# A change to a kernel

A Trainium2 kernel in Tile. Each change is traced through the code before it is run; then its result is given, and at the end why.

## The inputs

From the reference program:

~~~python
D_MODEL = 1024
BATCH = 1
SEQ = 256
DEPTH = 1
POOL_WINDOWS = (2, 4, 8, 16)
POOL_GROUPS = len(POOL_WINDOWS)
POOL_WIDTH = D_MODEL // 2
POOL_GROUP_DIM = POOL_WIDTH // POOL_GROUPS
ATTN_HEADS = 8
HEAD_DIM = 64
ATTN_WIDTH = ATTN_HEADS * HEAD_DIM
MOBA_BLOCK = 256
MOBA_TOPK = 3
MOBA_Q_CHUNK = 64
ROPE_THETA = 500000.0
ROT_DIM = HEAD_DIM // 4
N_BRANCHES = 2
IN_PROJ_WIDTH = POOL_WIDTH + 3 * ATTN_WIDTH + N_BRANCHES * D_MODEL
PEER_HEADS = 8
PEER_NKEYS = 128
PEER_EXPERTS = PEER_NKEYS * PEER_NKEYS
PEER_QDIM = 256
PEER_HALF = PEER_QDIM // 2
PEER_TOPK = 16
PEER_TOKEN_CHUNK = 128
EPS = 1e-6
NEG = -1e30
CHUNK = 64
N_HEADS_A = 8
N_HEADS_B = 8
D_A = N_HEADS_A * HEAD_DIM
D_B = N_HEADS_B * HEAD_DIM
D_MIX = D_A + D_B
N_LEFT_CHUNKS = 8
BAND_CHUNKS = N_LEFT_CHUNKS + 1
REL_CLIP = 128
Q_BLOCK = 128
D_FF = 2816
CONV_WIDTH = 3
LN_EPS = 1e-5
DEEPNORM_ALPHA = (2.0 * DEPTH) ** 0.25
DEEPNORM_BETA = (8.0 * DEPTH) ** -0.25
PROJ_COLS = 3 * D_A + N_HEADS_A + 3 * D_B
def setup_inputs(seed=0):
    out = dict(first_inputs(seed))
    for name, value in second_inputs(seed + 1).items():
        if name != "x":
            out[name + "_2"] = value
    return out
def setup_inputs(seed=0):
    import zlib
    import numpy as np
    out = dict(_drawn_inputs(seed))
    spreads = {}
    factors = {'b_ada': 4.549,
     'norm_mix_g': 8.0,
     'pool_scale': 3.049,
     'norm_ffn_g': 18.483,
     'norm_final_g': 2.731,
     'b_forget_2': 37.784,
     'rel_bias_2': 3.541,
     'ln1_b_2': 2.828,
     'conv_b_2': 6.493,
     'ln2_b_2': 2.839}
    for name, (base, spread) in spreads.items():
        noise = np.random.default_rng([zlib.crc32(name.encode()), seed]).standard_normal(out[name].shape)
        drawn = base * np.exp(spread * noise) if base else spread * noise
        out[name] = __import__('jax').numpy.asarray(drawn.astype(out[name].dtype))
    for name, factor in factors.items():
        out[name] = (out[name] * factor).astype(out[name].dtype)
    return out
~~~

## The kernel

This version passes the check below. Parts that the changes do not touch are left out, as marked.

~~~python
from contextlib import ExitStack
import concourse.bass as bass
import concourse.tile as tile
from concourse import mybir
from concourse._compat import with_exitstack
F32 = mybir.dt.float32
F32R = mybir.dt.float32r
I32 = mybir.dt.int32
U32 = mybir.dt.uint32
AF = mybir.ActivationFunctionType
OP = mybir.AluOpType
AX = mybir.AxisListType
T, D = 256, 1024
KC = D // 128
NKEY = 128
NH, K = 8, 16
BIG = 1e30
EPS = 1e-6
LN_EPS = 1e-5
ALPHA = 2.0 ** 0.25
D_FF = 2816
FC = D_FF // 128
class Weights:
    def __init__(self, nc, pool, blocks, raw_ahead, split_ahead):
        self.nc, self.pool, self.blocks = nc, pool, blocks
        self.raw_ahead, self.split_ahead = raw_ahead, split_ahead
        self.raw, self.parts, self.ring, self.n_raw, self.n_split = {}, {}, set(), 0, 0
        self.elsewhere = set()
        self.limit, self.queue = len(blocks), nc.sync
    def _tile(self, i, tag, dt, bufs):
        a, b = self.blocks[i][1]
        t = self.pool.tile([128, 1056], dt, tag=tag, name=tag, bufs=bufs)
        return t[:, :a * b].rearrange("p (a b) -> p a b", a=a)
    def _split(self, i):
        raw = self.raw[i]
        if not self.blocks[i][2]:
            self.parts[i] = raw
            return
        hi = self._tile(i, "hi", F32R, self.split_ahead)
        lo = self._tile(i, "lo", F32R, self.split_ahead)
        self.nc.scalar.copy(hi, raw)
        self.nc.vector.tensor_tensor(lo, raw, hi.bitcast(F32), op=OP.subtract)
        self.parts[i] = (hi, lo)
        self.ring.discard(i)
    def place(self, i, t):
        a, b = self.blocks[i][1]
        self.raw[i] = t[:, :a * b].rearrange("p (a b) -> p a b", a=a)
        self.queue.dma_start(self.raw[i], self.blocks[i][0])
    def prefetch(self, upto=None):
        upto = min(len(self.blocks) if upto is None else upto, self.limit)
        while self.n_raw < upto and (self.n_raw in self.elsewhere or len(self.ring) < self.raw_ahead):
            i = self.n_raw
            if i not in self.elsewhere:
                self.raw[i] = self._tile(i, "raw", F32, self.raw_ahead)
                self.queue.dma_start(self.raw[i], self.blocks[i][0])
                self.ring.add(i)
            self.n_raw += 1
    def ensure(self, first, upto):
        self.ring = {i for i in self.ring if i >= first}
        self.prefetch()
        while self.n_split < min(upto, self.n_raw):
            self._split(self.n_split)
            self.n_split += 1
            self.prefetch()
    def get(self, i, ahead=None):
        self.ensure(i, i + (ahead or self.split_ahead))
        return self.parts.pop(i)
class Steps:
    def __init__(self, *gens):
        self.gens = list(gens)
    def run(self, n=1):
        for _ in range(n):
            while self.gens:
                try:
                    next(self.gens[0])
                    break
                except StopIteration:
                    self.gens.pop(0)
    def drain(self):
        while self.gens:
            self.run()
@with_exitstack
def fused_blocks_kernel(ctx: ExitStack, tc: tile.TileContext, a, out: bass.AP):
    nc = tc.nc
    ctx.enter_context(tc.manual_schedule())
    const = ctx.enter_context(tc.tile_pool(name="const", bufs=1))
    big = ctx.enter_context(tc.tile_pool(name="big", bufs=1))
    wpool = ctx.enter_context(tc.tile_pool(name="wpool", bufs=1))
    ps = ctx.enter_context(tc.tile_pool(name="ps", bufs=1, space=bass.MemoryType.PSUM))
    def slot(tag, name, dt=F32):
        return big.tile([128, 2064 if tag in "CD" else 2048], dt, tag=tag, name=name)[:, 0:2048]
    def slot3(tag, name, a_, dt=F32):
        return slot(tag, name, dt).rearrange("p (a b) -> p a b", a=a_)
    mm_pool = []
    def open_mm():
        mm_es = ExitStack()
        mm_pool[:] = [mm_es, mm_es.enter_context(tc.tile_pool(name="mm", bufs=2, space=bass.MemoryType.PSUM))]
    def close_mm():
        mm_pool[0].close()
    def mm_tile():
        return mm_pool[1].tile([128, 512], F32, tag="mm", name="mm")
    def aux_tile(name="aux"):
        return ps.tile([128, 512], F32, tag="aux", name=name, bufs=2)
    def mm3(o, lh, ll, rh, rl, first, last):
        nc.tensor.matmul(o, lh, rh, start=first, stop=False)
        nc.tensor.matmul(o, lh, rl, start=False, stop=False)
        nc.tensor.matmul(o, ll, rh, start=False, stop=last)
    def keep_clock(o, x, n):
        for _ in range(n):
            nc.tensor.matmul(o, x[:, 0, 0:128], x[:, 0:2, :], start=True, stop=True)
    def split(hi, lo, src):
        nc.scalar.copy(hi, src)
        nc.vector.tensor_tensor(lo, src, hi.bitcast(F32), op=OP.subtract)
    blocks, W = [], {}
    def block(src, shape, do_split=True):
        blocks.append((src, shape, do_split))
        return len(blocks) - 1
    def cols(key, w, c0, n):
        src = w[:, c0:c0 + n].rearrange("(k p) f -> p k f", p=128)
        W[key] = [block(src[:, k:k + 4], (4, n)) for k in range(0, w.shape[0] // 128, 4)]
    def add_dot(n):
        W["dot", n] = block(a["w_ada_t"][n * 128:(n + 1) * 128].rearrange("p (o f) -> p o f", o=1), (1, 1024), False)
    def add_ada(g, kc, half):
        c0 = g * 2048 + half * 1024
        W["ada", g, kc, half] = block(a["w_ada"][0][kc * 128:(kc + 1) * 128, c0:c0 + 1024]
                                      .rearrange("p (o f) -> p o f", o=2), (2, 512), False)
    def in_block(j, g):
        src = a["w_in"][0][g * 512:(g + 1) * 512, j * 256:(j + 1) * 256].rearrange("(k p) f -> p k f", p=128)
        W.setdefault(("in", j), []).append(block(src, (4, 256)))
    FIRST, ADA_STEPS = (2, 3, 4, 5, 6, 7), (2, 2)
    for g in range(2):
        for kc in range(4 * g, 4 * g + 4):
            add_dot(8 + kc)
            add_dot(kc)
        for j in FIRST:
            in_block(j, g)
    later = [(g, kc, half) for g in (1, 2) for kc in range(KC) for half in range(2)]
    for j in (0, 1, 8, 9, 10, 11, 12, 13, 14, 15):
        for g in range(2):
            in_block(j, g)
            for _ in range(min(ADA_STEPS[g], len(later))):
                add_ada(*later.pop(0))
    for j in range(4):
# ... lines 144 to 150 left out
    for c0 in in2_order:
# ... lines 152 to 164 left out
    ws = Weights(nc, wpool, blocks, 7, 6)
    wq_blocks = [i for j in range(8) for i in W["wq", j]]
    WQ_SLOTS = {"G": 4, "K": 14, "J": 6, "I": 2}
    IN_SLOTS = {'A': [(0, 0), (0, 1)]}
    ws.elsewhere = {wq_blocks[first + n] for first in WQ_SLOTS.values() for n in range(2)}
    ws.elsewhere |= {W["in", j][g] for slot_blocks in IN_SLOTS.values() for j, g in slot_blocks}
    def place(tag):
        first = WQ_SLOTS[tag]
        t = slot3(tag, "wq" + tag, 2)
        for n in range(2):
            ws.place(wq_blocks[first + n], t[:, n])
    side, ada_side = [Steps()], [Steps()]
    def ends(outs, i, kc, n):
        return kc == 0 and i == 0, kc == n - 1 and i == len(outs) - 1
    def token_major(key, acts, outs, steps=(1, 1), shared=True, evac=None):
        n = len(W[key]) * 4
        for g, i in enumerate(W[key]):
# ... lines 182 to 191 left out
            side[0].run(steps[g])
    def feature_major(key, acts, outs, steps=(1, 1), evac=None):
        n = len(W[key]) * 4
        for g, i in enumerate(W[key]):
            w = ws.get(i)
            for f, o in enumerate(outs):
                fs = slice(f * 128, (f + 1) * 128)
                for k in range(4):
                    kc = 4 * g + k
                    h, l = acts(kc)
                    mm3(o, w[0][:, k, fs], w[1][:, k, fs], h, l, *ends(outs, f, kc, n))
            if evac and i == W[key][-1]:
                evac()
            ada_side[0].run(ADA_STEPS[g])
            side[0].run(steps[g])
    def parts(hi, lo):
        return lambda kc: (hi[:, kc, :], lo[:, kc, :])
    def halves(o):
        return [o[:, 0:256], o[:, 256:512]]
    def pair3(o):
        return o.rearrange("p (c t) -> p c t", c=2)
    c_col = const.tile([128, 2, KC], F32, name="c_col")
    nc.sync.dma_start(c_col[:, 0], a["c_t"])
    ada_buf = slot3("A", "ada_buf", 2)
    c_all, ada_out = ada_buf[:, 0], ada_buf[:, 1]
    nc.sync.dma_start(c_all, a["c"].to_broadcast([128, D]))
    xT = slot3("B", "xT", KC)
    nc.sync.dma_start(xT, a["x_t"])
    vcol = const.tile([128, 76], F32, name="vcol")
    nc.sync.dma_start(vcol, a["cols1"])
    ws.prefetch(6)
    ident = const.tile([128, 128], F32, name="ident")
    nc.scalar.dma_start(ident, a["ident"])
    es = ExitStack()
    tmp = es.enter_context(tc.tile_pool(name="tmp1", bufs=2))
    pp = es.enter_context(tc.tile_pool(name="pp1", bufs=1, space=bass.MemoryType.PSUM))
    open_mm()
    ones = const.tile([128, 128], F32, name="ones")
    nc.vector.memset(ones, 1.0)
    eps_t = const.tile([128, 2], F32, name="eps_t")
    nc.vector.memset(eps_t[:, 0:1], EPS)
    nc.vector.memset(eps_t[:, 1:2], LN_EPS)
    nc.scalar.activation(ada_out, c_all, AF.Sigmoid)
    nc.vector.tensor_tensor(c_all, c_all, ada_out, op=OP.mult)
    nc.scalar.activation(c_col[:, 1], c_col[:, 0], AF.Sigmoid)
    G_MIX, P_SCALE, G_FFN, G_FIN = 48, 56, 60, 68
    modc = const.tile([128, 48], F32, name="modc")
    def square_sums(o, sq, dcs):
        for dc in dcs:
            for t in range(2):
                nc.tensor.matmul(o[:, t:t + 1], sq[:, dc, t * 128:(t + 1) * 128], ones[:, 0:1],
                                 start=dc == 0 and t == 0, stop=dc == KC - 1 and t == 1)
    def rstd_rows(o, rstd):
        nc.scalar.activation(rstd, o[:, 0:2], AF.Sqrt, bias=eps_t[:, 0:1], scale=1.0 / D)
        nc.vector.reciprocal(rstd, rstd)
        rows = o[:, 128:384]
        for t in range(2):
            nc.tensor.matmul(rows[:, t * 128:(t + 1) * 128], rstd[:, t:t + 1].to_broadcast([128, 128]), ident,
                             start=t == 0, stop=t == 1)
        return rows
    def softmax(tmp, neg):
        mn = tmp.tile([128, 2], F32, tag="mn", name="mn")
        sm = tmp.tile([128, 2], F32, tag="sm", name="sm")
        p = tmp.tile([128, 384], F32, tag="p", name="p", bufs=3)
# ... lines 256 to 265 left out
    def attention(pp, tmp, qT, kT, v, logits, y_hi, y_lo, heads=range(8), y_bufs=1):
        p, pts, yp = {}, {}, {}
        for i in range(8 + 3):
            if 0 <= i - 2 < 8:
                h = heads[i - 2]
                pt = pp.tile([128, 512], F32, tag="s", name="pt", bufs=2)[:, 0:384]
                for n in range(3):
                    nc.tensor.transpose(pt[:, n * 128:(n + 1) * 128], p[h][:, n * 128:(n + 1) * 128], ident)
                pts[h] = tmp.tile([128, 384], F32, tag="pts", name="pts")
                nc.scalar.copy(pts[h], pt)
            if 0 <= i - 3 < 8:
                h = heads[i - 3]
                c, b = h // 2, 64 * (h % 2)
                if b == 0:
                    yp[c] = pp.tile([128, 256], F32, tag="y", name="yp", bufs=y_bufs)
# ... lines 281 to 287 left out
            if i < 8:
                h = heads[i]
                c, b = h // 2, 64 * (h % 2)
                sc = pp.tile([128, 512], F32, tag="s", name="sc", bufs=2)[:, 0:384]
                q, k = qT[b:b + 64, c, :], kT[b:b + 64, c, :]
                for n, (o, qs, ks) in enumerate(((sc[:, 0:128], q[:, 0:128], k[:, 0:128]),
                                                 (sc[:, 128:384], q[:, 128:256], k))):
                    nc.tensor.matmul(o, qs, ks, start=True, stop=logits.add is None)
                    if logits.add:
                        logits.add(h, o, n)
                neg = tmp.tile([128, 384], F32, tag="neg", name="neg")
                logits.finish(h, neg, sc)
                p[h] = softmax(tmp, neg)
            yield
    sq = slot3("E", "sq", KC)
    rstd = const.tile([128, 2], F32, name="rstd")
    nc.scalar.activation(sq, xT, AF.Square)
    xn = slot3("F", "xn", KC)
    def mod_dot(n):
        w = ws.get(W["dot", n], 1)
        nc.vector.scalar_tensor_tensor(ada_out, w[:, 0], 1.0, c_all, op0=OP.mult, op1=OP.mult, accum_out=modc[:, n:n + 1])
    mod_row = {}
    def modulation():
        for g in (1, 2):
            mp = pp.tile([128, 512], F32, tag="o", name="mp")
            for kc in range(KC):
                for half in range(2):
                    w = ws.get(W["ada", g, kc, half])
                    for n in range(2):
                        j = 2 * half + n
                        nc.tensor.matmul(mp[32 * j:32 * j + 32, :], c_rep[:, kc, :], w[:, n, :],
                                         start=kc == 0, stop=kc == KC - 1, tile_position=(0, 32 * j))
                    if (kc, half) == (KC - 1, 1):
                        mod_row[g] = tmp.tile([128, 512], F32, tag="modrow", name="modrow", bufs=1)
# ... lines 322 to 325 left out
    def mod_columns(g):
        mt = aux_tile("mt")
        for b in range(4):
            nc.tensor.transpose(mt[:, b * 128:(b + 1) * 128], mod_row[g][:, b * 128:(b + 1) * 128], ident)
        v = mt.rearrange("p (b j r) -> p j b r", b=4, j=4)[:, :, :, 0]
        s = slice(16 * g, 16 * g + 16)
        nc.vector.tensor_tensor(modc[:, s].rearrange("p (j b) -> p j b", j=4), v,
                                vcol[:, s].rearrange("p (j b) -> p j b", j=4), op=OP.add)
    A1 = const.tile([128, KC], F32, name="A1")
    def subtract(lo, full, hi):
        nc.vector.tensor_tensor(lo, full, hi.bitcast(F32), op=OP.subtract)
    def affine_split(his, los, fulls, srcs, scales, biases, between=None):
        last = None
        for hi, lo, f, src, scale, bias in zip(his, los, fulls, srcs, scales, biases):
            nc.scalar.activation(hi, src, AF.Identity, bias=bias, scale=scale)
            nc.vector.tensor_scalar(f, src, scale, bias, op0=OP.mult, op1=OP.add)
            if last:
                subtract(*last)
            last = (lo, f, hi)
            if between:
                next(between, None)
        subtract(*last)
    def blocks_of(t):
        return [t[:, kc, :] for kc in range(KC)]
    def columns(t, c0=0):
        return [t[:, c0 + kc:c0 + kc + 1] for kc in range(KC)]
    hh, hl = slot3("C", "hh", KC, F32R), slot3("D", "hl", KC, F32R)
    full = (tmp.tile([128, 256], F32, tag="mtmp", name="mtmp", bufs=2) for _ in range(KC))
    qk = slot3("G", "qk", 8)
    qT, kT = qk[:, 0:4, :], qk[:, 4:8, :]
    uv = slot3("H", "uv", 4)
    utok, vtok = uv[:, 0:2, :], uv[:, 2:4, :]
    h_parts = parts(hh, hl)
    first_ps = [mm_tile(), mm_tile()] + [pp.tile([128, 512], F32, tag=tag, name="first_ps", bufs=bufs)
                                         for tag, bufs in (("o", 1), ("y", 1), ("s", 2), ("s", 2))]
    raws, turned = slot3("E", "qk_raw", 4), slot3("F", "qk_turned", 4)
    def turn(n):
        for i, k in ((0, 8), (8, 0)):
            dst, src = (t[:, n:n + 2].rearrange("(b p) j f -> b p j f", b=2) for t in (turned, raws))
            eng = (nc.gpsimd, nc.scalar)[i // 8]
            for b in range(2):
                eng.dma_start(dst[b, i:i + 8], src[b, k:k + 8])
    def rope(n):
        t, dst = pair3(turned[:, n]), qk[:, 2 * n:2 * n + 2, :]
        nc.vector.tensor_tensor(t, t, cs[:, 1:2, :].to_broadcast([128, 2, 256]), op=OP.mult)
        nc.vector.tensor_tensor(dst, pair3(raws[:, n]), cs[:, 0:1, :].to_broadcast([128, 2, 256]), op=OP.mult)
        nc.vector.tensor_tensor(dst, dst, t, op=OP.add)
    for g in range(2):
        ks = slice(4 * g, 4 * g + 4)
        for kc in range(4 * g, 4 * g + 4):
            mod_dot(8 + kc)
            mod_dot(kc)
            if kc == 2:
                sq_ps = aux_tile()
                square_sums(sq_ps, sq, range(KC))
                rs = rstd_rows(sq_ps, rstd)
            if kc in (3, 4):
                nc.vector.tensor_tensor(xn[:, ks], xT[:, ks], rs[:, None, :].to_broadcast([128, 4, 256]), op=OP.mult)
        for c0 in (4 * g, 8 + 4 * g):
            nc.vector.tensor_tensor(modc[:, c0:c0 + 4], modc[:, c0:c0 + 4], vcol[:, c0:c0 + 4], op=OP.add)
        nc.vector.scalar_tensor_tensor(A1[:, ks], modc[:, 8 + 4 * g:12 + 4 * g], 1.0,
                                       vcol[:, G_MIX + 4 * g:G_MIX + 4 * g + 4], op0=OP.add, op1=OP.mult)
        if g == 1:
            for tag, slot_blocks in IN_SLOTS.items():
                t = slot3(tag, "w_in" + tag, 2)
                for n, (j, half) in enumerate(slot_blocks):
                    ws.place(W["in", j][half], t[:, n])
        affine_split(blocks_of(hh)[ks], blocks_of(hl)[ks], full, blocks_of(xn)[ks], columns(A1)[ks], columns(modc)[ks],
                     (ws.ensure(W["in", FIRST[0]][g], W["in", FIRST[0]][g] + n) for n in (0, 0, 1, 1)))
        if g == 0:
            rope_c = slot("J", "rope_c")
            cs = rope_c[:, 0:512].rearrange("p (a b) -> p a b", a=2)
            nc.scalar.dma_start(cs, a["rope"])
        if g == 1:
            nc.gpsimd.memset(turned, 0.0)
            nc.vector.tensor_tensor(c_col[:, 0], c_col[:, 0], c_col[:, 1], op=OP.mult)
            c_rep = tmp.tile([128, KC, 32], F32, name="c_rep", bufs=1)
            nc.vector.tensor_copy(c_rep, c_col[:, 0, :, None].to_broadcast([128, KC, 32]))
        for j, o in zip(FIRST, first_ps):
            w = ws.get(W["in", j][g])
            for i, oi in enumerate(halves(o)):
                for k in range(4):
                    kc = 4 * g + k
                    h, l = h_parts(kc)
                    if j < 6:
                        fs = slice(i * 128, (i + 1) * 128)
                        mm3(oi, w[0][:, k, fs], w[1][:, k, fs], h, l, *ends(halves(o), i, kc, KC))
                    else:
                        ts = slice(i * 128, (i + 1) * 128)
                        mm3(oi, h[:, ts], l[:, ts], w[0][:, k, :], w[1][:, k, :], *ends(halves(o), i, kc, KC))
            if g == 0 and j == FIRST[-1]:
                keep_clock(aux_tile(), hh, 14)
            if g == 1:
                if j in (5, 7):
                    for n in range(2):
                        rope(j - 5 + n)
                if j < 6:
                    nc.scalar.activation(raws[:, j - 2], o, AF.Copy, scale=-0.125 if j < 4 else 1.0)
                    if j in (3, 5):
                        turn(j - 3)
                else:
                    nc.scalar.copy(vtok[:, :, (j - 6) * 256:(j - 5) * 256], pair3(o))
    cmask = const.tile([128, 384], F32, name="cmask")
    nc.sync.dma_start(cmask, a["cmask"])
    pool_c = slot("K", "pool_c")
    band, pw = (pool_c[:, c].rearrange("p (g f) -> p g f", g=4) for c in (slice(0, 1536), slice(1536, 2048)))
    nc.sync.dma_start(band, a["band"])
    nc.sync.dma_start(pw, a["pool_w"][0].rearrange("g i o -> i g o"))
    keyT = slot3("L", "keyT", 16)
    nc.sync.dma_start(keyT, a["keys_t"])
    ada_side[0] = Steps(modulation())
    def token_block(j, dst):
        o = mm_tile()
        token_major(("in", j), h_parts, halves(o))
        c0 = (j % 2) * 256
        nc.scalar.copy(dst[:, :, c0:c0 + 256], pair3(o))
    class CausalLogits:
        add = None
        @staticmethod
        def finish(h, neg, sc):
            nc.vector.tensor_tensor(neg, sc, cmask, op=OP.add)
    def two_parts(tag, name):
        t = slot3(tag, name, 8, F32R)
        return t[:, 0:4, :], t[:, 4:8, :]
    yh, yl = two_parts("I", "y_moba")
    poh, pol = two_parts("J", "y_pool")
    def pool_steps():
        df = {}
        for i in range(5):
            if i > 0:
# ... lines 456 to 458 left out
                m = tmp.tile([128, 256], F32, tag="pm", name="pm")
                nc.scalar.activation(m, o[:, :256], AF.Copy, scale=vcol[:, P_SCALE + g:P_SCALE + g + 1])
                split(poh[:, g, :], pol[:, g, :], m)
            if i < 4:
# ... lines 463 to 466 left out
                df[i] = tmp.tile([128, 256], F32, tag="df", name="df")
# ... lines 468 to 476 left out
        def evac():
            if j == 11:
                nc.scalar.activation(gate[0][:, 0:6], gate[0][:, 0:6], AF.Sigmoid)
            nc.scalar.activation(gate[b][:, fc:fc + 2, :], pair3(o), AF.Copy if j < 11 else AF.Sigmoid)
        feature_major(("in", j), h_parts, halves(o), evac=evac)
    side[0].drain()
    warm = const.tile([128, 1], F32, name="warm")
    nc.scalar.activation(warm, eps_t[:, 0:1], AF.Sqrt)
    mh, ml = slot3("H", "mh", KC, F32R), slot3("A", "ml", KC, F32R)
    for j in range(4):
        m = []
        for n, (key, y) in enumerate((("bp", parts(poh, pol)), ("ba", parts(yh, yl)))):
            o = mm_tile()
            feature_major((key, j), y, halves(o))
            t = tmp.tile([128, 2, 256], F32, tag=("rtmp", "qraw")[n], name=f"m{n}")
# ... lines 492 to 498 left out
    A2 = const.tile([128, KC], F32, name="A2")
# ... lines 500 to 502 left out
    xah, xal = (big.tile([128, KC, 258], F32R, tag=tag, name=name) for tag, name in (("C", "xah"), ("D", "xal")))
    for n in range(2):
        split(xah[:, :, 256 + n], xal[:, :, 256 + n], shift2)
    sq_ps = aux_tile("sq_ps2")
# ... lines 507 to 513 left out
        for dc in (2 * j, 2 * j + 1):
# ... lines 515 to 517 left out
        for dc in (2 * j, 2 * j + 1):
# ... lines 519 to 522 left out
    rs = const.tile([128, 256], F32, name="rs")
# ... lines 524 to 527 left out
    pp = es.enter_context(tc.tile_pool(name="pp2", bufs=1, space=bass.MemoryType.PSUM))
    open_mm()
    kp = es.enter_context(tc.tile_pool(name="kp", bufs=2))
    iota16 = const.tile([128, 16], F32, name="iota16")
    nc.gpsimd.iota(iota16, pattern=[[1, 16]], base=0, channel_multiplier=0, allow_small_or_imprecise_dtypes=True)
    scores, experts, gsm = {}, {}, {}
    def queries(h):
        first = W["wq", h][0]
        w = [ws.get(first, 2), ws.get(first + 1, 1)]
        qv = kp.tile([128, 512], F32, tag="qv", name="qv", bufs=1)
        cq = kp.tile([128, 2], F32, tag="cq", name="cq")
        def product(f, o, kcs):
            for kc in kcs:
                wh, wl = (p[:, kc % 4, f * 128:(f + 1) * 128] for p in w[kc // 4])
                mm3(o, wh, wl, xah[:, kc, :], xal[:, kc, :], kc == 0, kc == KC - 1)
            if kc == KC - 1:
                nc.scalar.copy(cq[:, f:f + 1], o[:, 256:257])
        def shifted(f, o):
            q = qv[:, f * 256:(f + 1) * 256]
            nc.vector.tensor_tensor(q, o[:, 0:256], rs, op=OP.mult)
            nc.scalar.activation(q, q, AF.Identity, bias=cq[:, f:f + 1])
# ... lines 549 to 567 left out
        scores[h] = kp.tile([128, 4, 128], F32, tag="scores", name="scores", bufs=8)
# ... lines 569 to 573 left out
    def eight(lists, k0):
        for vals, idx, src in lists:
            nc.vector.max(vals[:, k0:k0 + 8], src)
        for vals, idx, src in lists:
            nc.vector.max_index(idx[:, k0:k0 + 8], vals[:, k0:k0 + 8], src)
    def replace(lists):
        for vals, idx, src in lists:
            nc.vector.match_replace(src, vals[:, 0:8], src, -3e38)
    def topk(t, h):
        s = scores["first" if (t, h) == (0, 0) else h][:, 2 * t:2 * t + 2]
        sv = kp.tile([128, 2, K], F32, tag="sv", name="sv")
        si = kp.tile([128, 2, K], U32, tag="si", name="si")
        cv = kp.tile([128, K], F32, tag="cv", name="cv")
        ci = kp.tile([128, K], U32, tag="ci", name="ci")
        lists = [(sv[:, i], si[:, i], s[:, i]) for i in range(2)]
        first = (t, h) == (0, 0)
        cand = kp.tile([128, K, K], F32, tag="cand", name="cand", bufs=1)
        flat = cand.rearrange("p a b -> p (a b)")
        sif = kp.tile([128, 2, K], F32, tag="sif", name="sif")
        def candidates(n):
            c = flat[:, 0:n * n].rearrange("p (a b) -> p a b", a=n)
            nc.vector.tensor_tensor(c, sv[:, 0, 0:n, None].to_broadcast([128, n, n]),
                                    sv[:, 1, None, 0:n].to_broadcast([128, n, n]), op=OP.add)
            nc.vector.tensor_copy(sif[:, :, 0:n], si[:, :, 0:n])
        rc = kp.tile([128, 2, K], U32, tag="rc", name="rc", bufs=1)
        rcf = kp.tile([128, 2, K], F32, tag="rcf", name="rcf", bufs=1)
        sel = kp.tile([128, 2, K], F32, tag="sel", name="sel")
        ex = kp.tile([128, K], I32, tag="ex", name="ex", bufs=3)
        experts[t, h] = ex
        def select(k0, n, bits=4):
# ... lines 604 to 609 left out
            eq = kp.tile([128, 2, n, K], F32, tag="eq", name="eq", bufs=1)[:, :, :, 0:m]
# ... lines 611 to 643 left out
        ng = kp.tile([128, 1], F32, tag="ng", name="ng")
        nc.vector.tensor_single_scalar(ng, cv[:, 0:1], -1.0, op=OP.mult)
        g = kp.tile([128, K], F32, tag="g", name="g", bufs=3)
        sm = kp.tile([128, 1], F32, tag="gs", name="gs")
        nc.scalar.activation(g, cv, AF.Exp, bias=ng, accum_out=sm)
# ... lines 649 to 652 left out
        yield
    def token_rows(o, src, t, c0, n):
        for i in range(n):
            nc.tensor.transpose(o[:, i * 128:(i + 1) * 128], src[:, c0 + i, t * 128:(t + 1) * 128], ident)
    tags = {"u": ["E", "H", "I"], "v": ["A", "G", "J"]}
    tables = {"u": a["peer_u"][0], "v": a["peer_v"][0]}
    counts, rows = {"u": 0, "v": 0}, {}
    def gather(kind, unit, k):
        if k % 2 == 0:
            rows[kind] = slot3(tags[kind][counts[kind] % 3], kind + "rows", 2)
            counts[kind] += 1
        g = rows[kind][:, k % 2, :]
        nc.gpsimd.indirect_dma_start(out=g, out_offset=None, in_=tables[kind],
                                     in_offset=bass.IndirectOffsetOnAxis(ap=experts[unit][:, k:k + 1], axis=0))
        return g
    st = const.tile([128, 4], F32, name="st")
# ... lines 669 to 695 left out
    ws.limit = first_in2 + 2
# ... lines 697 to 705 left out
        ks = slice(4 * g, 4 * g + 4)
        nc.gpsimd.tensor_tensor(h2T[:, ks], xT[:, ks], rs[:, None, :].to_broadcast([128, 4, 256]), op=OP.mult)
    for kc in range(KC):
        nc.scalar.activation(h2T[:, kc, :], h2T[:, kc, :], AF.Identity, bias=shift2[:, kc:kc + 1], scale=A2[:, kc:kc + 1])
    h2rows = pp.tile([128, 1024], F32, tag="h2", name="h2rows")
# ... lines 711 to 715 left out
    dot = kp.tile([128, 1024], F32, tag="dot", name="dot", bufs=1)
    more_queries = Steps(*(queries(h) for h in range(1, NH)))
    units = [(t, h) for t in range(2) for h in range(NH)]
    HK = K // 2
# ... lines 720 to 722 left out
    for n, run in enumerate(runs + [None]):
        prev = runs[n - 1] if n else None
        if run:
            unit, half = run
            after = units[n // 2 + 1] if n // 2 + 1 < len(units) else None
            if half == 0:
                act = kp.tile([128, K], F32, tag="act", name="act")
                if after and n:
                    next_topk = Steps(topk(*after))
            if n == 14:
                ws.ensure(first_in2, first_in2 + 2)
                close_mm()
                pp_rows = es.enter_context(tc.tile_pool(name="pp_rows", bufs=1, space=bass.MemoryType.PSUM))
                h2rows_1 = pp_rows.tile([128, 1024], F32, name="h2rows_1")
# ... lines 737 to 750 left out
        if prev and prev[0][1] == 0 and prev[1] == 0:
            acc = pp.tile([128, 1024], F32, tag=("acc", "h2")[prev[0][0]], name="acc")
        for k in range(HK):
# ... lines 754 to 767 left out
            if prev:
                dg = kp.tile([128, 128], F32, tag="dg", name="dg", bufs=3)
# ... lines 770 to 778 left out
        if run:
            if half == 1:
                next_topk.drain()
            w = kp.tile([128, HK], F32, tag="wgt", name="wgt")
# ... lines 783 to 794 left out
    vb_ps = pp.tile([128, 1024], F32, tag="acc", name="vb_ps")
# ... lines 796 to 798 left out
    def band_values(t):
        ts = slice(t * 128, (t + 1) * 128)
        for n in range(2):
            o = vb_ps[:, n * 512 + t * 256:n * 512 + (t + 1) * 256]
            for kc in range(KC):
                (h, l), (wh, wl) = x_parts(kc), (p[:, kc % 4, :] for p in vb_w[n][kc // 4])
                mm3(o, h[:, ts], l[:, ts], wh, wl, kc == 0 and t == 0, kc == KC - 1 and t == 1)
# ... lines 806 to 815 left out
    pp = es.enter_context(tc.tile_pool(name="pp3", bufs=1, space=bass.MemoryType.PSUM))
    open_mm()
    fp = es.enter_context(tc.tile_pool(name="fp", bufs=2))
    biases = [slot(tag, "bias")[:, :1536].rearrange("p (h s) -> p h s", h=4) for tag in "AF"]
# ... lines 820 to 823 left out
    tri = fp.tile([128, 128], F32, name="tri", bufs=1)
    nc.sync.dma_start(tri, a["tri"])
    bfg = fp.tile([128, 8], F32, name="bfg", bufs=1)
    nc.sync.dma_start(bfg, a["b_forget_2"].to_broadcast([128, 8]))
    col2 = const.tile([128, 192], F32, name="col2")
# ... lines 829 to 835 left out
    ftok = fp.tile([128, 2, 8], F32, name="ftok", bufs=1)
    lf = fp.tile([128, 2, 8], F32, name="lf", bufs=1)
    ncum = fp.tile([128, 2, 8], F32, name="ncum", bufs=1)
    def features2(c0, dst, scale, steps=(0, 0)):
        o = mm_tile()
        feature_major(("in2", c0), x_parts, halves(o), steps,
                      evac=lambda: nc.scalar.activation(dst, pair3(o), AF.Copy, scale=scale))
    def tokens2(c0, dst, steps=(0, 0)):
        o = mm_tile()
        token_major(("in2", c0), x_parts, halves(o), steps, evac=lambda: nc.scalar.copy(dst, pair3(o)))
    class FoxLogits:
        @staticmethod
        def add(h, o, i):
            l0 = lf[:, 0, h:h + 1].to_broadcast([128, 128])
            if i == 0:
                nc.tensor.matmul(o, l0, tri, start=False, stop=True)
            else:
                l1 = lf[:, 1, h:h + 1].to_broadcast([128, 128])
                nc.tensor.matmul(o[:, 0:128], l0, tri, start=False, stop=False)
                nc.tensor.matmul(o[:, 128:256], l0, ones, start=False, stop=False)
                nc.tensor.matmul(o[:, 128:256], l1, tri, start=False, stop=True)
        @staticmethod
        def finish(h, neg, sc):
            for i, s in enumerate((slice(0, 128), slice(128, 384))):
                nc.vector.scalar_tensor_tensor(neg[:, s], sc[:, s], ncum[:, i, h:h + 1], cmask[:, s],
                                               op0=OP.add, op1=OP.add)
    class BandLogits:
        add = None
        @staticmethod
        def finish(h, neg, sc):
            nc.vector.tensor_tensor(neg, sc, biases[h // 4][:, h % 4], op=OP.subtract)
# ... lines 867 to 875 left out
    def evac():
        for t in range(2):
            nc.vector.tensor_tensor(ftok[:, t], os_[t][:, 256:264], bfg, op=OP.add)
            nc.scalar.copy(va[:, t, 256:512], os_[t][:, 0:256])
    token_major(("in2", 1280), x_parts, [o[:, 0:264] for o in os_], (1, 1), shared=False, evac=evac)
    sp_ = fp.tile([128, 2, 8], F32, name="sp_", bufs=1)
    nc.vector.scalar_tensor_tensor(sp_, ftok, -1.0, ftok, op0=OP.mult, op1=OP.max)
    nc.scalar.activation(sp_, sp_, AF.Exp, scale=-1.0)
    nc.scalar.activation(sp_, sp_, AF.Ln, bias=1.0)
    nc.vector.scalar_tensor_tensor(lf, ftok, 0.0, sp_, op0=OP.min, op1=OP.subtract)
    def cum_steps():
        o = aux_tile()
        nc.tensor.matmul(o[:, 0:8], tri, lf[:, 0], start=True, stop=True)
        nc.tensor.matmul(o[:, 8:16], ones, lf[:, 0], start=True, stop=False)
        nc.tensor.matmul(o[:, 8:16], tri, lf[:, 1], start=False, stop=True)
        nc.scalar.activation(ncum, o[:, 0:16].rearrange("p (t h) -> p t h", t=2), AF.Copy, scale=-1.0)
        yield
# ... lines 893 to 902 left out
    def out2(g, j, t, w, y, order):
        ts = slice(t * 128, (t + 1) * 128)
        for k in order:
            h, l = y(k)
            mm3(mixed[t][j // 2][:, (j % 2) * 256:(j % 2 + 1) * 256], h[:, ts], l[:, ts], w[0][:, k, :], w[1][:, k, :],
                g == 1 and j % 2 == 0 and k == 0, g == 0 and j % 2 == 1 and k == 1)
# ... lines 909 to 914 left out
    def row_stats(fp, bs):
        mv = fp.tile([128, 4], F32, tag="mv", name="mv")
        nc.vector.bn_aggr(mv[:, 0:2], bs.rearrange("p a b -> p (a b)"))
        nc.scalar.activation(mv[:, 2:3], mv[:, 1:2], AF.Sqrt, bias=eps_t[:, 1:2])
        return mv
# ... lines 920 to 922 left out
    bs = fp.tile([128, 2, 2, 6], F32, name="bs", bufs=1)
    nc.scalar.activation(warm, eps_t[:, 0:1], AF.Sqrt)
    col_halves = [slice(n * 512, (n + 1) * 512) for n in range(2)]
    def residual(r, x, o, t, n, bs):
        s = col_halves[n]
        nc.vector.scalar_tensor_tensor(r[:, t, s], x[:, t, s], ALPHA, o, op0=OP.mult, op1=OP.add)
        nc.vector.bn_stats(bs[:, t, n], r[:, t, s])
    def to_features(t, n, o):
        ts = slice(t * 128, (t + 1) * 128)
        for k in range(4):
            nc.tensor.transpose(o[:, k * 128:(k + 1) * 128], xm[:, t, (4 * n + k) * 128:(4 * n + k + 1) * 128], ident)
        return lambda: split(xh2[:, 4 * n:4 * n + 4, ts], xl2[:, 4 * n:4 * n + 4, ts], o.rearrange("p (k t) -> p k t", k=4))
    def layer_norm(dst, r, t, mv, gb, n, between=None):
        s = col_halves[n]
        nc.vector.scalar_tensor_tensor(dst[:, t, s], r[:, t, s], mv[:, 0:1], gb[:, 0, s], op0=OP.subtract, op1=OP.mult)
        if between:
            between()
        if n == 0:
            nc.vector.reciprocal(mv[:, 2:3], mv[:, 2:3])
        nc.vector.scalar_tensor_tensor(dst[:, t, s], dst[:, t, s], mv[:, 2:3], gb[:, 1, s], op0=OP.mult, op1=OP.add)
    def norm_columns(mv):
        nc.vector.reciprocal(mv[:, 2:3], mv[:, 2:3])
        nc.vector.scalar_tensor_tensor(mv[:, 3:4], mv[:, 0:1], -1.0, mv[:, 2:3], op0=OP.mult, op1=OP.mult)
    def layer_norm_gpsimd(dst, r, t, mv, gb, n):
        s = col_halves[n]
        nc.scalar.activation(dst[:, t, s], r[:, t, s], AF.Identity, bias=mv[:, 3:4], scale=mv[:, 2:3])
        nc.gpsimd.tensor_tensor(dst[:, t, s], dst[:, t, s], gb[:, 0, s], op=OP.mult)
        nc.gpsimd.tensor_tensor(dst[:, t, s], dst[:, t, s], gb[:, 1, s], op=OP.add)
    def layer_norm_vector(dst, r, t, mv, gb, n):
        s = col_halves[n]
        nc.vector.scalar_tensor_tensor(dst[:, t, s], r[:, t, s], mv[:, 0:1], gb[:, 0, s], op0=OP.subtract, op1=OP.mult)
        nc.vector.scalar_tensor_tensor(dst[:, t, s], dst[:, t, s], mv[:, 2:3], gb[:, 1, s], op0=OP.mult, op1=OP.add)
# ... lines 955 to 967 left out
    for j in range(4):
# ... lines 969 to 971 left out
        if j > 1:
            finish_split = to_features(0, j - 2, pp.tile([128, 512], F32, tag="s", name="x0T", bufs=2))
            if j == 2:
                finish_split()
    keep_clock(pp.tile([128, 512], F32, tag="y", name="unread", bufs=2), yah, 14)
# ... lines 977 to 986 left out
    pp = es.enter_context(tc.tile_pool(name="pp4", bufs=1, space=bass.MemoryType.PSUM))
    open_mm()
    fp = es.enter_context(tc.tile_pool(name="fp4", bufs=2))
    down = [[pp.tile([128, 512], F32, tag=f"down{t}{n}", name=f"down{t}{n}") for n in range(2)] for t in range(2)]
    def conv(o, c, tag):
        u = fp.tile([128, 2, 256], F32, tag=tag, name=tag)
        for f in range(2):
            src, dst = o[:, f * 256:(f + 1) * 256], u[:, f, :]
            nc.scalar.activation(dst, src, AF.Identity, bias=ccol[:, 3, c + f:c + f + 1],
                                 scale=ccol[:, 2, c + f:c + f + 1])
            for n in (1, 2):
                nc.vector.scalar_tensor_tensor(dst[:, n:], src[:, :256 - n], ccol[:, 2 - n, c + f:c + f + 1],
                                               dst[:, n:], op0=OP.mult, op1=OP.add)
        return u
# ... lines 1001 to 1003 left out
    bs = fp.tile([128, 2, 2, 6], F32, name="bs", bufs=1)
    y = {}
    def down_proj(kc, w, tiles=(0, 1), column_halves=(0, 1)):
        yh_, yl_ = y[kc // 2]
        for t in tiles:
            ts = slice((kc % 2) * 256 + t * 128, (kc % 2) * 256 + (t + 1) * 128)
            for n in column_halves:
                ns = slice(n * 512, (n + 1) * 512)
                mm3(down[t][n], yh_[:, ts], yl_[:, ts], w[0][:, 0, ns], w[1][:, 0, ns], kc == 0, kc == FC - 1)
    for j in range(FC // 2 + 1):
# ... lines 1014 to 1041 left out
        if j < FC // 2:
            nc.scalar.activation(us[1], us[1], AF.Gelu_apprx_tanh)
            nc.vector.tensor_tensor(us[0], us[0], us[1], op=OP.mult)
            y[j] = [fp.tile([128, 512], F32R, tag=n, name=n) for n in ("yh", "yl")]
# ... lines 1046 to 1048 left out
_NAMES = ["c", "w_ada", "w_in", "pool_w", "w_branch_pool", "w_branch_attn", "w_out", "peer_wq", "peer_u", "peer_v", "w_in_2", "b_forget_2", "w_out_2", "ln1_g_2", "ln1_b_2", "w_up_2",
# ... lines 1050 to 1052 left out
    half = 8
    inv = np.float32(500000.0) ** (-np.arange(half, dtype=np.float32) / np.float32(half))
    ang = np.arange(T, dtype=np.float32)[:, None] * inv[None, :].astype(np.float32)
    rope = np.zeros((128, 2, T), np.float32)
# ... lines 1057 to 1068 left out
        full = np.zeros((T, T), np.float32)
# ... lines 1070 to 1077 left out
def kernel(**inputs):
# ... lines 1079 to 1099 left out
    aps = {n: nc.dram_tensor(f"in_{n}_dram", v.shape, _mybir.dt.from_np(v.dtype), kind="ExternalInput").ap()
           for n, v in arrays.items()}
    o = nc.dram_tensor("out_0_dram", (1, T, D), _mybir.dt.from_np(np.dtype("float32")), kind="ExternalOutput").ap()
# ... lines 1103 to 1107 left out
~~~

## The check

Each version is built for the chip and then run in the instruction-level simulator with its race detector on. The run must end, and the outputs must be finite and agree with the reference within bounds. A version can fail by a data race, a semaphore race, a deadlock, NaN or inf, wrong values, a read of memory that it has not written, or a refusal by the build. The simulator fills memory that was never written with NaN and refuses most reads of bytes that still belong to an earlier tile. Tile gives a tile its slot at its first write; tiles of one tag take their slots in the order in which the code first writes them, while other ready work may be reordered; a deadlock over slots is found when the kernel is built.

## Change 1, to the kernel above

~~~diff
--- before.py
+++ after.py
@@ -39,7 +39,8 @@
         hi = self._tile(i, "hi", F32R, self.split_ahead)
         lo = self._tile(i, "lo", F32R, self.split_ahead)
         self.nc.scalar.copy(hi, raw)
-        self.nc.vector.tensor_tensor(lo, raw, hi.bitcast(F32), op=OP.subtract)
+        eng = self.nc.gpsimd if self.blocks[i][2] == "pool" else self.nc.vector
+        eng.tensor_tensor(lo, raw, hi.bitcast(F32), op=OP.subtract)
         self.parts[i] = (hi, lo)
         self.ring.discard(i)
     def place(self, i, t):
@@ -127,13 +128,16 @@
     def in_block(j, g):
         src = a["w_in"][0][g * 512:(g + 1) * 512, j * 256:(j + 1) * 256].rearrange("(k p) f -> p k f", p=128)
         W.setdefault(("in", j), []).append(block(src, (4, 256)))
-    FIRST, ADA_STEPS = (2, 3, 4, 5, 6, 7), (2, 2)
-    for g in range(2):
-        for kc in range(4 * g, 4 * g + 4):
+    ADA_STEPS = (2, 2)
+    FIRST_GROUPS = ((0, 1), (2, 3), (4, 5), (6,), (7,))
+    for group in FIRST_GROUPS:
+        for kc in group:
             add_dot(8 + kc)
             add_dot(kc)
-        for j in FIRST:
-            in_block(j, g)
+        for kc in group:
+            rows = a["w_in"][0][kc * 128:(kc + 1) * 128]
+            W["first", kc] = [block(rows[:, 512:1536].rearrange("p (f c) -> p f c", f=8), (8, 128)),
+                              block(rows[:, 1536:2048].rearrange("p (o c) -> p o c", o=1), (1, 512), "pool")]
     later = [(g, kc, half) for g in (1, 2) for kc in range(KC) for half in range(2)]
     for j in (0, 1, 8, 9, 10, 11, 12, 13, 14, 15):
         for g in range(2):
@@ -210,16 +214,17 @@
         return [o[:, 0:256], o[:, 256:512]]
     def pair3(o):
         return o.rearrange("p (c t) -> p c t", c=2)
-    c_col = const.tile([128, 2, KC], F32, name="c_col")
-    nc.sync.dma_start(c_col[:, 0], a["c_t"])
     ada_buf = slot3("A", "ada_buf", 2)
     c_all, ada_out = ada_buf[:, 0], ada_buf[:, 1]
-    nc.sync.dma_start(c_all, a["c"].to_broadcast([128, D]))
+    nc.scalar.dma_start(c_all, a["c"].to_broadcast([128, D]))
+    ws.prefetch(2)
     xT = slot3("B", "xT", KC)
     nc.sync.dma_start(xT, a["x_t"])
     vcol = const.tile([128, 76], F32, name="vcol")
     nc.sync.dma_start(vcol, a["cols1"])
     ws.prefetch(6)
+    c_col = const.tile([128, 2, KC], F32, name="c_col")
+    nc.scalar.dma_start(c_col[:, 0], a["c_t"])
     ident = const.tile([128, 128], F32, name="ident")
     nc.scalar.dma_start(ident, a["ident"])
     es = ExitStack()
@@ -301,7 +306,11 @@
             yield
     sq = slot3("E", "sq", KC)
     rstd = const.tile([128, 2], F32, name="rstd")
-    nc.scalar.activation(sq, xT, AF.Square)
+    warm_up = aux_tile("warm_up")
+    for _ in range(18):
+        nc.tensor.matmul(warm_up[:, 0:128], ones, ones, start=True, stop=True)
+    for half in (slice(0, 4), slice(4, 8)):
+        nc.scalar.activation(sq[:, half], xT[:, half], AF.Square)
     xn = slot3("F", "xn", KC)
     def mod_dot(n):
         w = ws.get(W["dot", n], 1)
@@ -334,23 +343,7 @@
     A1 = const.tile([128, KC], F32, name="A1")
     def subtract(lo, full, hi):
         nc.vector.tensor_tensor(lo, full, hi.bitcast(F32), op=OP.subtract)
-    def affine_split(his, los, fulls, srcs, scales, biases, between=None):
-        last = None
-        for hi, lo, f, src, scale, bias in zip(his, los, fulls, srcs, scales, biases):
-            nc.scalar.activation(hi, src, AF.Identity, bias=bias, scale=scale)
-            nc.vector.tensor_scalar(f, src, scale, bias, op0=OP.mult, op1=OP.add)
-            if last:
-                subtract(*last)
-            last = (lo, f, hi)
-            if between:
-                next(between, None)
-        subtract(*last)
-    def blocks_of(t):
-        return [t[:, kc, :] for kc in range(KC)]
-    def columns(t, c0=0):
-        return [t[:, c0 + kc:c0 + kc + 1] for kc in range(KC)]
     hh, hl = slot3("C", "hh", KC, F32R), slot3("D", "hl", KC, F32R)
-    full = (tmp.tile([128, 256], F32, tag="mtmp", name="mtmp", bufs=2) for _ in range(KC))
     qk = slot3("G", "qk", 8)
     qT, kT = qk[:, 0:4, :], qk[:, 4:8, :]
     uv = slot3("H", "uv", 4)
@@ -370,61 +363,66 @@
         nc.vector.tensor_tensor(t, t, cs[:, 1:2, :].to_broadcast([128, 2, 256]), op=OP.mult)
         nc.vector.tensor_tensor(dst, pair3(raws[:, n]), cs[:, 0:1, :].to_broadcast([128, 2, 256]), op=OP.mult)
         nc.vector.tensor_tensor(dst, dst, t, op=OP.add)
-    for g in range(2):
-        ks = slice(4 * g, 4 * g + 4)
-        for kc in range(4 * g, 4 * g + 4):
+    def modulated(kc):
+        full = tmp.tile([128, 256], F32, tag="mtmp", name="mtmp", bufs=2)
+        scale, bias = A1[:, kc:kc + 1], modc[:, kc:kc + 1]
+        nc.scalar.activation(hh[:, kc], xn[:, kc], AF.Identity, bias=bias, scale=scale)
+        nc.scalar.activation(full, xn[:, kc], AF.Identity, bias=bias, scale=scale)
+        subtract(hl[:, kc], full, hh[:, kc])
+    def evacuate(j):
+        if j < 6:
+            nc.scalar.activation(raws[:, j - 2], first_ps[j - 2], AF.Copy, scale=-0.125 if j < 4 else 1.0)
+            if j in (3, 5):
+                turn(j - 3)
+        else:
+            nc.scalar.copy(vtok[:, j - 6, :], first_ps[j - 2])
+    n_first = W["first", KC - 1][1] + 1
+    for group in FIRST_GROUPS:
+        ks = slice(group[0], group[-1] + 1)
+        for kc in group:
             mod_dot(8 + kc)
             mod_dot(kc)
-            if kc == 2:
-                sq_ps = aux_tile()
-                square_sums(sq_ps, sq, range(KC))
-                rs = rstd_rows(sq_ps, rstd)
-            if kc in (3, 4):
-                nc.vector.tensor_tensor(xn[:, ks], xT[:, ks], rs[:, None, :].to_broadcast([128, 4, 256]), op=OP.mult)
-        for c0 in (4 * g, 8 + 4 * g):
-            nc.vector.tensor_tensor(modc[:, c0:c0 + 4], modc[:, c0:c0 + 4], vcol[:, c0:c0 + 4], op=OP.add)
-        nc.vector.scalar_tensor_tensor(A1[:, ks], modc[:, 8 + 4 * g:12 + 4 * g], 1.0,
-                                       vcol[:, G_MIX + 4 * g:G_MIX + 4 * g + 4], op0=OP.add, op1=OP.mult)
-        if g == 1:
-            for tag, slot_blocks in IN_SLOTS.items():
-                t = slot3(tag, "w_in" + tag, 2)
-                for n, (j, half) in enumerate(slot_blocks):
-                    ws.place(W["in", j][half], t[:, n])
-        affine_split(blocks_of(hh)[ks], blocks_of(hl)[ks], full, blocks_of(xn)[ks], columns(A1)[ks], columns(modc)[ks],
-                     (ws.ensure(W["in", FIRST[0]][g], W["in", FIRST[0]][g] + n) for n in (0, 0, 1, 1)))
-        if g == 0:
+        if group[0] == 0:
+            sums = aux_tile("sums")[:, 0:256]
+            for dc in range(KC):
+                nc.tensor.matmul(sums, ones, sq[:, dc, :], start=dc == 0, stop=dc == KC - 1)
+            rs = sq[:, 0, :]
+            nc.scalar.activation(rs, sums, AF.Sqrt, bias=eps_t[:, 0:1], scale=1.0 / D)
+            nc.vector.reciprocal(rs, rs)
+        nc.gpsimd.tensor_tensor(xn[:, ks], xT[:, ks], rs[:, None, :].to_broadcast([128, len(group), 256]), op=OP.mult)
+        both = modc[:, 0:16].rearrange("p (a k) -> p a k", a=2)[:, :, ks]
+        nc.vector.tensor_tensor(both, both, vcol[:, 0:16].rearrange("p (a k) -> p a k", a=2)[:, :, ks], op=OP.add)
+        nc.vector.scalar_tensor_tensor(A1[:, ks], modc[:, 8 + ks.start:8 + ks.stop], 1.0,
+                                       vcol[:, G_MIX + ks.start:G_MIX + ks.stop], op0=OP.add, op1=OP.mult)
+        for kc in group:
+            modulated(kc)
+        for kc in group:
+            first, last = kc == 0, kc == KC - 1
+            w = [ws.get(i, min(4, n_first - i)) for i in W["first", kc]]
+            for f in range(8):
+                mm3(halves(first_ps[f // 2])[f % 2], w[0][0][:, f], w[0][1][:, f], hh[:, kc, :], hl[:, kc, :],
+                    first and f % 2 == 0, last and f % 2 == 1)
+                if last and f % 2:
+                    evacuate(2 + f // 2)
+            for t in range(2):
+                ts = slice(t * 128, (t + 1) * 128)
+                mm3(first_ps[4 + t], hh[:, kc, ts], hl[:, kc, ts], w[1][0][:, 0], w[1][1][:, 0], first, last)
+                if last:
+                    evacuate(6 + t)
+        if group[0] == 0:
             rope_c = slot("J", "rope_c")
             cs = rope_c[:, 0:512].rearrange("p (a b) -> p a b", a=2)
             nc.scalar.dma_start(cs, a["rope"])
-        if g == 1:
             nc.gpsimd.memset(turned, 0.0)
             nc.vector.tensor_tensor(c_col[:, 0], c_col[:, 0], c_col[:, 1], op=OP.mult)
             c_rep = tmp.tile([128, KC, 32], F32, name="c_rep", bufs=1)
             nc.vector.tensor_copy(c_rep, c_col[:, 0, :, None].to_broadcast([128, KC, 32]))
-        for j, o in zip(FIRST, first_ps):
-            w = ws.get(W["in", j][g])
-            for i, oi in enumerate(halves(o)):
-                for k in range(4):
-                    kc = 4 * g + k
-                    h, l = h_parts(kc)
-                    if j < 6:
-                        fs = slice(i * 128, (i + 1) * 128)
-                        mm3(oi, w[0][:, k, fs], w[1][:, k, fs], h, l, *ends(halves(o), i, kc, KC))
-                    else:
-                        ts = slice(i * 128, (i + 1) * 128)
-                        mm3(oi, h[:, ts], l[:, ts], w[0][:, k, :], w[1][:, k, :], *ends(halves(o), i, kc, KC))
-            if g == 0 and j == FIRST[-1]:
-                keep_clock(aux_tile(), hh, 14)
-            if g == 1:
-                if j in (5, 7):
-                    for n in range(2):
-                        rope(j - 5 + n)
-                if j < 6:
-                    nc.scalar.activation(raws[:, j - 2], o, AF.Copy, scale=-0.125 if j < 4 else 1.0)
-                    if j in (3, 5):
-                        turn(j - 3)
-                else:
-                    nc.scalar.copy(vtok[:, :, (j - 6) * 256:(j - 5) * 256], pair3(o))
+    for tag, slot_blocks in IN_SLOTS.items():
+        t = slot3(tag, "w_in" + tag, 2)
+        for n, (j, half) in enumerate(slot_blocks):
+            ws.place(W["in", j][half], t[:, n])
+    for n in range(4):
+        rope(n)
     cmask = const.tile([128, 384], F32, name="cmask")
     nc.sync.dma_start(cmask, a["cmask"])
     pool_c = slot("K", "pool_c")
~~~

### Trace

1. The hunks, in order.
- `_split`: the subtract goes to `nc.gpsimd` for blocks marked "pool".
- Block list: `FIRST` is replaced by `FIRST_GROUPS`, with two blocks per kc, (8,128) and (1,512).
- Start-up loads: `c_all` and `c_col` move to the scalar queue, and `ws.prefetch(2)` precedes `xT`.
- 18 warm-up matmuls go to an "aux" bank, and the Square is cut in two.
- `affine_split`, `blocks_of`, `columns` and `full` go.
- Main loop: five groups; `rs` lives in `sq[:, 0]` (tag E); `xn` (tag F) is written by gpsimd per group; `first_ps` accumulates per kc; `evacuate` runs at kc 7. The rope load, `memset(turned)` and `c_rep` sit under `if group[0] == 0`. `place` and `rope` follow the loop.

2. Gpsimd subtract. Its operands are `lo`, `raw` and `hi.bitcast(F32)`, all from `wpool`, which is SBUF. The Trainium skill's PSUM page bars GpSimd from PSUM only, so this placement is legal. `_split` also tests `not self.blocks[i][2]`, and "pool" is truthy, so the block is still split.

3. Block numbers.
- Group (0,1): dots 0-3, weights 4-7.
- Group (2,3): dots 8-11, weights 12-15.
- Group (4,5): dots 16-19, weights 20-23.
- Group (6,): dots 24-25, weights 26-27.
- Group (7,): dots 28-29, weights 30-31.

`n_first` = 32. Block 32 is `W["in", 0][0]`, which is in `elsewhere`.

Can it be split before `place`? `get(27, 4)` reaches 31, `get(30, 2)` reaches 32 exclusive, and `get(31, 1)` also reaches 32 exclusive. Block 32 therefore keeps waiting until `place`, after the loop. The limit `min(4, n_first - i)` closes this.

4. Ring capacity.
- `prefetch(6)` has raws 0-5, and `get(0,1)` adds 6. Dots 1, 2 and 3 let in 7, 8 and 9, each after the earlier dot's read has been issued.
- `get(4,4)` first adds 10, then splits 4-7 and lets in 11-14, so the ring is {8..14}, seven entries for seven buffers.
- `get(5,4)` covers block 8, a dot whose `parts` is just its raw.
- In the middle, `get(20,4)` splits 20-23 and `get(21,4)` covers dot 24.
- At most four hi/lo pairs ahead are live in the paired gets, against six buffers.

Does the end stall? Blocks 30 and 31 are two pairs. The weight ring shows no cycle.

5. PSUM. `first_ps` uses mm (2), o, y and s (2), six banks; aux takes two, which makes eight. For kc 0, f even starts, which clears the bank's bits. f odd has start False and overwrites its own 256 columns, whose bits are clear. Stop comes at kc 7, f odd. The Trainium skill's PSUM page describes exactly this first_mm-once idiom for disjoint columns. `first_ps[4+t]` is 512 fp32 columns, one bank. `warm_up` reads `ones`, already memset, and is never read. `sums` takes the other aux slot and is read by the Sqrt.

6. Shapes. Columns 512:1536 are j 2-5: f//2 gives j-2 and f%2 the half. Columns 1536:2048 are j 6-7, and token tile t goes to `vtok[:, t, :]`, width 512. That agrees with the earlier layout. `both` selects modc columns ks and 8+ks, for group (6,) columns 6 and 14. The added vcol columns are the same.

7. `rs = sq[:, 0, :]`. The ones-matmul gives every partition the sum over d, so `rs` is already a row on all partitions. The Sqrt overwrites `sq[:, 0]` after the eight matmuls that read `sq`, a dependency that Tile tracks. `raws` shares tag E and is first written by `evacuate(2)` at kc 7. The last read of `rs` is the gpsimd multiply of group (7,), written before that. Tag E is handed over in a workable order.

8. Does tag F, bufs=1, receive the same care? Two tiles use it: `xn = slot3("F", "xn", KC)` and `turned`, from `slot3("F", "qk_turned", 4)`. `xn` is first written in group (0,1) by `nc.gpsimd.tensor_tensor(xn[:, ks], xT[:, ks], ...)` with ks 0:2, and read by `modulated(0)` and `modulated(1)`. Then, still in that first trip, `if group[0] == 0:` runs `nc.gpsimd.memset(turned, 0.0)`. This is the first write of `turned`, so it asks for slot F.

9. Is `xn` finished there? Trip 2 writes `xn[:, 2:4]` and reads it in `modulated(2)` and `modulated(3)`. Trip 3 uses 4:6, trip 4 uses 6, and trip 5 uses 7, the last read being `modulated(7)`. The release of `xn` depends on all its accessors, so slot F cannot be free before trip 5. The memset needs that release, yet stands earlier on the same gpsimd stream than the trip-2 `xn` write. The kernel enters `tc.manual_schedule()`, and GpSimd instructions issue in stream order. The cycle is: memset waits for the release of `xn`, the release waits for the trip-2 multiply, and the multiply stands behind the memset.

10. Could the early `tile()` call for `turned` have settled the slot? A slot is given at the first write, and the call also stood before the first `xn` write. In the old loop the memset was under `if g == 1`, after the g=1 `affine_split`, the last reader of `xn`. The old condition carried that order; the new one drops it. Could reordering help? Moving the memset past trip 5 would be needed, and nothing in the manual schedule does that. `turned` has no other tag and the pool has one buffer per tag.

11. Other moves in that `if`. `rope_c` takes tag J; `poh`/`pol` take J later, after `rope`. `c_rep` reads `c_col`, loaded by the scalar queue and completed by the Sigmoid before it. Tag A: `place` comes after all `mod_dot` uses of `ada_buf`. Uses of `columns` or `blocks_of` in left-out lines cannot be judged.

12. Weighing: the slot cycle on F follows from printed lines and holds for every schedule that keeps the gpsimd order. It would be met while slots are assigned, before any value is computed. The other places close. The forecast is a deadlock over slot F, found when the kernel is built.

Verdict before the run: it deadlocks (chance of passing: 4 in 100).

### Result

The version deadlocked.

~~~text
DeadlockException: Deadlock detected!
Tile qk_turned_145 (needed by I-268, InstMemset from kernel.py::416) is waiting for a slot of tag 'F' of pool 'big' (bufs=1); all of that tag's slots are held by xn_132.
Tile raw_299 (needed by I-300, InstDMACopy from kernel.py::56) is waiting for a slot of tag 'raw' (without tag= or offset=, a tile's tag is its name) of pool 'wpool' (bufs=7); all of that tag's slots are held by raw_192, raw_198, raw_204, raw_273, raw_276, raw_279, raw_293.
If the tiles on a line above must be live at the same time, raise bufs= for their tag or give some of them another tag.
  line 1101, in kernel: with _tile.TileContext(nc) as tc:
~~~

## Trying a fix

Steps 8 to 10 found this: `qk_turned_145` is `turned`, I-268 its memset, `xn_132` the holder of tag F. The `raw_299` line likely follows. The memset must follow the last gpsimd multiply into `xn` yet precede `evacuate(3)`, whose `turn` writes `turned`.

~~~diff
--- before.py
+++ after.py
@@ -397,4 +397,6 @@
         for kc in group:
             modulated(kc)
+        if ks.stop == KC:
+            nc.gpsimd.memset(turned, 0.0)
         for kc in group:
             first, last = kc == 0, kc == KC - 1
@@ -414,5 +416,4 @@
             cs = rope_c[:, 0:512].rearrange("p (a b) -> p a b", a=2)
             nc.scalar.dma_start(cs, a["rope"])
-            nc.gpsimd.memset(turned, 0.0)
             nc.vector.tensor_tensor(c_col[:, 0], c_col[:, 0], c_col[:, 1], op=OP.mult)
             c_rep = tmp.tile([128, KC, 32], F32, name="c_rep", bufs=1)
~~~

The memset now follows every write and read of `xn`, so its wait for slot F rests only on earlier instructions. It still precedes the `turn` DMAs and the `rope` reads. Block 31's "pool" subtract then stands behind it, which closes no cycle. By count the ring keeps at most seven raws and the six hi/lo buffers suffice, so the second message line should go too. What remains is a value fault or race that the deadlock hid. Chance of passing: 86 in 100.

The patched version passed the check.

The run confirms that moving the memset removes both waits named in the message; the patched version was not run on a chip. The patch cures the fault for the check. It gives up clearing `turned` in the first trip and keeps the rest of the change. The "must" in the cause holds, while both tiles share F, for when the memset runs. A separate tag for `xn` would be another place to mend, at the price of more space or another tag's order.

## Why change 1 failed

The deciding rule is that a tile takes its slot at its first write and the slot is freed only after all accessors. It comes from the stated rules of the check and of Tile, and the message confirms it.

In the old loop the memset stood under `if g == 1`, after the last reads of `xn`.

On a chip. The build stops while the instructions are being ordered, so no program exists and nothing reaches a chip.

The trace in hindsight. The forecast was right, with the right cause. Steps 8 and 9 decided it, and step 10 named what protected the old order. One statement in step 8 is false: it says that two tiles use tag F, but the printed line `biases = [slot(tag, "bias")[:, :1536].rearrange("p (h s) -> p h s", h=4) for tag in "AF"]` gives F a further tile, much later. This does not touch the cycle between `xn` and `turned`. Step 10 is false where it says that the memset would have to move past trip 5. It has to come after the gpsimd multiply into `xn` inside trip 5, as in the patch; past the whole trip it would follow the `turn` DMAs of `evacuate(3)` and `evacuate(5)` and zero what they wrote. The recount of step 4 gives the same ring, {8..14} after `get(4,4)`. Its "no cycle" is not contradicted by the `raw_299` line, since the patched version keeps the ring's code unchanged and passes.

Step 11 left open the uses of `columns` and `blocks_of` in left-out lines; the patched version shows that nothing there breaks the build. Its pass also settles, for the simulator, the weight ring, the shared PSUM banks, tags A, E and J, and the early block 32. The trace named no second fault, and the run showed none.

To carry over. When a first write is moved earlier, as into an earlier trip of a split loop, check whether the tile whose slot it needs still has accesses after it, and whether any of them waits for that write, for instance because it is queued behind it on the same engine.
